# A change to a kernel

A Trainium2 kernel in raw Bass. Each change is traced through the code before it is run; then its result is given, and at the end why.

## The inputs

From the reference program:

~~~python
D_MODEL = 1024
BATCH = 1
SEQ = 256
DEPTH = 1
CHUNK = 64
Q_BLOCK = 128
HEAD_DIM = 64
N_HEADS_A = 8
N_HEADS_B = 8
N_IDX_HEADS = 8
IDX_DIM = 64
MAX_SELECTED_KEYS = 256
ROT_DIM = HEAD_DIM // 4
ROPE_THETA = 500000.0
N_EXPERTS = 32
TOP_K = 4
D_EXPERT = D_MODEL
SWIGLU_LIMIT = 7.0
SWIGLU_ALPHA = 1.702
EXPERT_BLOCK = 256
RMS_EPS = 1e-6
PROJ_WIDTHS = (N_HEADS_A * HEAD_DIM, HEAD_DIM, HEAD_DIM, N_IDX_HEADS * IDX_DIM, IDX_DIM, N_IDX_HEADS, N_HEADS_B * HEAD_DIM, N_HEADS_B * HEAD_DIM, N_HEADS_B * HEAD_DIM, D_MODEL, D_MODEL)
D_PROJ = sum(PROJ_WIDTHS)
kernel_name = 'hybrid_dsa_stickbreak_moe_block'
_drawn_inputs = setup_inputs
def setup_inputs(seed: int = 0) -> dict:
    key = jax.random.key(seed)
    ks = jax.random.split(key, 16)
    def normal(k, shape, scale):
        return jax.random.normal(k, shape, jnp.float32) * scale
    L = DEPTH
    wa = N_HEADS_A * HEAD_DIM
    wb = N_HEADS_B * HEAD_DIM
    return {
        'x': normal(ks[0], (BATCH, SEQ, D_MODEL), 1.0),
        'norm_mix_g': 1.0 + normal(ks[1], (L, D_MODEL), 0.02),
        'w_in': normal(ks[2], (L, D_MODEL, D_PROJ), D_MODEL ** -0.5),
        'q_norm_g': 1.0 + normal(ks[3], (L, HEAD_DIM), 0.02),
        'k_norm_g': 1.0 + normal(ks[4], (L, HEAD_DIM), 0.02),
        'w_proj_a': normal(ks[5], (L, wa, D_MODEL), wa ** -0.5),
        'w_proj_b': normal(ks[6], (L, wb, D_MODEL), wb ** -0.5),
        'w_out': normal(ks[7], (L, D_MODEL, D_MODEL), D_MODEL ** -0.5),
        'norm_ffn_g': 1.0 + normal(ks[8], (L, D_MODEL), 0.02),
        'w_router': normal(ks[9], (L, D_MODEL, N_EXPERTS), D_MODEL ** -0.5),
        'b_router': normal(ks[10], (L, N_EXPERTS), 0.01),
        'w_gate_up': normal(ks[11], (L, N_EXPERTS, D_MODEL, 2 * D_EXPERT), D_MODEL ** -0.5),
        'b_gate_up': normal(ks[12], (L, N_EXPERTS, 2 * D_EXPERT), 0.01),
        'w_down': normal(ks[13], (L, N_EXPERTS, D_EXPERT, D_MODEL), D_EXPERT ** -0.5),
        'b_down': normal(ks[14], (L, N_EXPERTS, D_MODEL), 0.01),
    }
def setup_inputs(seed=0):
    import zlib
    import numpy as np
    out = dict(_drawn_inputs(seed))
    spreads = {}
    factors = {'q_norm_g': 7.078, 'k_norm_g': 5.212, 'b_gate_up': 8.0, 'b_down': 8.0}
    for name, (base, spread) in spreads.items():
        noise = np.random.default_rng([zlib.crc32(name.encode()), seed]).standard_normal(out[name].shape)
        drawn = base * np.exp(spread * noise) if base else spread * noise
        out[name] = jnp.asarray(drawn.astype(out[name].dtype))
    for name, factor in factors.items():
        out[name] = (out[name] * factor).astype(out[name].dtype)
    return out
~~~

## The kernel

This version passes the check below. Parts that the changes do not touch are left out, as marked.

~~~python
from contextlib import ExitStack
import numpy as np
import concourse.bass as bass
from concourse import mybir
F32 = mybir.dt.float32
BF16 = mybir.dt.bfloat16
I32 = mybir.dt.int32
U32 = mybir.dt.uint32
ALU = mybir.AluOpType
ACT = mybir.ActivationFunctionType
AX_X = mybir.AxisListType.X
P = 128
D = 1024
KC = D // P
SEQ = 256
TB = SEQ // P
# ... lines 17 to 23 left out
THETA = 500000.0
NE = 32
# ... lines 26 to 32 stand in the diff
FF = 1024
EPS = 1e-6
LIMIT = 7.0
# ... lines 36 to 41 stand in the diff
NTM = 1224
C_ID, C_LNEG, C_ONEG, C_STRICT, C_ONES = 0, 128, 256, 384, 512
C_SLOT, C_ADM, C_CAUSAL = 640, 768, 1280
C_COS, C_SINN, C_SIN, C_E32, C_OFF = 1664, 1696, 1712, 1728, 1760
C_EYE = 1764
C_W = 1796
def shape_constants():
    c = np.zeros((P, C_W), np.float32)
    p = np.arange(P)[:, None]
    q = np.arange(P)[None, :]
    c[:, C_ID:C_ID + P] = p == q
    c[:, C_LNEG:C_LNEG + P] = -1.0 * (p >= q)
# ... lines 54 to 60 stand in the diff
        c[:, C_ADM + b * SEQ:C_ADM + (b + 1) * SEQ] = np.where(key < (t // CHUNK + 1) * CHUNK, 0.0, NEG)
    diag = np.where(p < q, 0.0, NEG)
# ... lines 63 to 76 left out
def hybrid_block(nc, x, norm_mix_g, w_in, q_norm_g, k_norm_g, w_proj_a, w_proj_b, w_out,
                 norm_ffn_g, w_router, b_router, w_gate_up, b_gate_up, w_down, b_down, consts, out):
    with ExitStack() as ctx:
        def sb(name, shape, dt=F32):
            return ctx.enter_context(nc.sbuf_tensor(name, shape, dt))
        def sem(name):
            return ctx.enter_context(nc.semaphore(name))
        ring = sb("ring", [P, 12 * 2048])
        unit = sb("unit", [P, 2, 4096])
        cst = sb("cst", [P, C_W])
        X = sb("X", [P, TB, D])
        XR = sb("XR", [P, TB, D])
        XT = sb("XT", [P, KC, SEQ])
        qkv = sb("qkv", [P, 2304])
# ... lines 91 to 93 left out
        G = sb("G", [P, KC, 2, SEQ])
        att = sb("att", [P, 2048])
        SC = att[:, 0:512].rearrange("p (b t) -> p b t", b=TB)
        MB = att[:, 512:1024].rearrange("p (b t) -> p b t", b=TB)
# ... lines 98 to 112 stand in the diff
        KBT = slot(6, 1024, 1024).rearrange("p (j t) -> p j t", j=NP2)
        QIT = slot(7, 0, 1024).rearrange("p (j t) -> p j t", j=NP2)
# ... lines 115 to 117 left out
        W2 = slot(9)
        TM = ring[:, 2048 * 10:2048 * 10 + TB * NTM].rearrange("p (b n) -> p b n", b=TB)
# ... lines 120 to 124 left out
        gm = hTf = gflat[:, 0:512]
# ... lines 126 to 130 left out
        OH = ofl[:, 256:384].rearrange("p (b s) -> p b s", b=TB)
        PG = ofl[:, 384:640].rearrange("p (b s) -> p b s", b=TB)
        RK = ofl[:, 640:704].rearrange("p (e b) -> p e b", b=TB)
        GE = ofl[:, 704:768].rearrange("p (e b) -> p e b", b=TB)
# ... lines 135 to 170 stand in the diff
        unit_in = [sem(f"unit_in{u}") for u in range(14)]
        w_full = [sem(f"w_full{s}") for s in range(PLACES)]
        own_full = [sem(f"own_full{s}") for s in range(OWN)]
        w_used = sem("w_used")
# ... lines 175 to 183 stand in the diff
        m_ti, v_ti, m_ta, v_ta = sem("m_ti"), sem("v_ti"), sem("m_ta"), sem("v_ta")
        m_sc, a_relu, v_sum = sem("m_sc"), sem("a_relu"), sem("v_sum")
        m_lg, v_lg, a_ex, v_pr = sem("m_lg"), sem("v_lg"), sem("a_ex"), sem("v_pr")
        m_pt, v_pt, m_pv, v_pv = sem("m_pt"), sem("v_pt"), sem("m_pv"), sem("v_pv")
        m_bz, a_bl, v_bs = sem("m_bz"), sem("a_bl"), sem("v_bs")
        m_bc, v_ba, a_bp, m_bv, a_bo = sem("m_bc"), sem("v_ba"), sem("a_bp"), sem("m_bv"), sem("a_bo")
        a_sig, m_mg, v_mg, m_wo = sem("a_sig"), sem("m_mg"), sem("v_mg"), sem("m_wo")
        m_lr, v_tk, a_ge, v_as, m_rk, v_rk = (sem(n) for n in ("m_lr", "v_tk", "a_ge", "v_as", "m_rk", "v_rk"))
        m_g, a_g, v_gp = sem("m_g"), sem("a_g"), sem("v_gp")
        d_oh, m_ga, d_xt, m_gu = sem("d_oh"), sem("m_ga"), sem("d_xt"), sem("m_gu")
        d_gm, a_sg, d_act, m_ht, d_ht = sem("d_gm"), sem("a_sg"), sem("d_act"), sem("m_ht"), sem("d_ht")
# ... lines 195 to 197 left out
        m_end, v_out, outs = sem("m_end"), sem("v_out"), sem("outs")
# ... lines 199 to 215 left out
        def piece_src(e, s):
            if s < 8:
                return w_gate_up[0, e, s * P:(s + 1) * P, :]
            r = (s - 8) * 2 * P
# ... lines 220 to 226 stand in the diff
        def place_of(e, s):
            if e == 0 and s >= PIECES - OWN:
                return own_place[s - (PIECES - OWN)], own_full[s - (PIECES - OWN)], 1
            r = turn_of(e, s)
            return place[r % PLACES], w_full[r % PLACES], r // PLACES + 1
# ... lines 232 to 235 left out
        def _(sp):
            for b in range(TB):
                sp.dma_start(X[:, b, :], x[0, b * P:(b + 1) * P, :]).then_inc(in_x[b], 16)
            sp.dma_start(ident, consts[:, C_ID:C_ID + P]).then_inc(in_id, 16)
# ... lines 240 to 261 stand in the diff
                    e0, s0 = (0, before) if before < PIECES - OWN else divmod(before + OWN, PIECES)
                    if s0 == 7:
                        sp.wait_ge(m_gu, e0 + 1)
                    elif s0 == PIECES - 1:
                        sp.wait_ge(m_y, e0 + 1)
                    else:
                        sp.wait_ge(w_used, e0 * (PIECES - 2) + freed(s0))
                load_piece(e, s)
            sp.wait_ge(v_pv, 2)
            sp.wait_ge(a_bo, NP2)
# ... lines 272 to 281 left out
            sp.wait_ge(v_mg, KC)
            load_piece(0, 11)
            sp.wait_ge(y_zero, 1)
            for hf in range(2):
                sp.dma_start(ysb[64 * hf:64 * hf + NE, :], b_down[0, :, hf * 512:(hf + 1) * 512]).then_inc(in_bd, 16)
            sp.wait_ge(m_wo, 4)
            for s in range(2, 6):
                load_piece(0, s)
            for s in range(4, 7):
# ... lines 291 to 297 stand in the diff
                    load_after_release(e, s)
            sp.wait_ge(v_rk, 1)
            most = sp.value_load(CNT[0:1, 0:1], min_val=0, max_val=SEQ)
            with sp.If(most > SLOTS):
                sp.wait_ge(m_y, BREAK)
                with sp.Fori(0, NE) as e:
                    sp.wait_ge(o_pe, e * (6 * OB) + 1)
                    for s in range(PIECES):
                        dst = place[s] if s < 8 else place[s].rearrange("p (k n) -> p k n", k=2)
                        sp.dma_start(dst, piece_src(e, s)).then_inc(o_full, 16)
                sp.wait_ge(o_pe, NE * 6 * OB + 1)
            for e in range(BREAK, NE):
                for s in range(PIECES):
# ... lines 311 to 317 stand in the diff
            nc.gpsimd.memset(mhalf[:, :], -0.5).then_inc(p_half, 1)
            pool.dma_start(qg[:, 0, :], q_norm_g.partition_broadcast(P)[:, 0, :]).then_inc(in_v, 16)
            pool.dma_start(qg[:, 1, :], k_norm_g.partition_broadcast(P)[:, 0, :]).then_inc(in_v, 16)
            pool.dma_start(br[:, :], b_router.partition_broadcast(P)[:, 0, :]).then_inc(in_v, 16)
            nc.gpsimd.memset(ONEB[:, :], 1.0).then_inc(bias_ok, 1)
            nc.gpsimd.memset(zero[:, :], 0.0).then_inc(z_ok, 1)
            def inverse_root(n, count):
                pool.wait_ge(v_ms, count)
                nc.gpsimd.tensor_tensor(sm[:, 40:40 + n], sm[:, 20:20 + n], mhalf[:, 0:n], ALU.pow).then_inc(p_rt, 1)
# ... lines 327 to 350 stand in the diff
            nhalf = [0]
            def half_bank():
# ... lines 353 to 356 left out
            def close_half(ins):
                ins.then_inc(m_half, 1)
                nhalf[0] += 1
            def token_half(u, b, n):
                if b == 0:
                    pe.wait_ge(unit_in[u], 16 * len(units[u]))
                bank = half_bank()
# ... lines 364 to 367 left out
            def column_half(u, hf):
                if hf == 0:
                    pe.wait_ge(unit_in[u], 16)
                bank = half_bank()
# ... lines 372 to 401 left out
            def head_products(qT, kT, b, base, nk):
                for j in range(NP2):
                    for r in range(2):
                        h = slice(64 * r, 64 * r + 64)
                        if nk == SEQ:
                            dst = Ap[:, 2 * r + j // 2, (j % 2) * SEQ:(j % 2 + 1) * SEQ]
                        else:
                            dst = Ap[:, base + r, j * P:(j + 1) * P]
                        last = mm(dst, qT[h, j, b * P:(b + 1) * P], kT[h, 0:nk], start=True, stop=True)
                return last
            def b_logits(p):
# ... lines 413 to 417 left out
                for r in range(2):
                    h = slice(64 * r, 64 * r + 64)
                    last = mm(Bp[:, r, SEQ:384], KBT[h, p, P:SEQ], QBT[h, p, P:SEQ], start=False, stop=False,
                              skip_group_check=True)
                last.then_inc(m_bz, 1)
            def b_sums(p):
                pe.wait_ge(v_bs, p + 1)
                for r in range(2):
                    mm(Bp[:, r, 0:384], lneg, SPt[:, r, :], start=False, stop=False, skip_group_check=True)
                    last = mm(Bp[:, r, P:SEQ], oneg, SPt[:, r, SEQ:384], start=False, stop=True,
                              skip_group_check=True)
                last.then_inc(m_bc, 1)
            def b_values(p):
                pe.wait_ge(a_bp, p + 1)
                for r in range(2):
                    c = slice((2 * p + r) * HD, (2 * p + r + 1) * HD)
                    mm(Bp[64 * r:64 * r + 64, 0, 0:SEQ], VBt[:, 0, c], ET[:, r, 0:SEQ], start=True, stop=False,
                       skip_group_check=True)
# ... lines 436 to 503 left out
            for c in range(KC):
# ... lines 505 to 508 left out
                for ab, (u, o) in enumerate(((10, OAT), (11, OBT))):
                    pe.wait_ge(unit_in[u], 16)
                    for j in range(NP2):
# ... lines 512 to 573 stand in the diff
                              w[:, q * 512:(q + 1) * 512], start=False, stop=k == KC - 1, skip_group_check=True)
                return last
# ... lines 576 to 579 left out
            def down(w, s):
                for half in range(2):
                    k = 2 * s + half
                    for hf in range(2):
                        last = mm(Yps[64 * hf:64 * hf + 64, :], hT[:, k % 4, k // 4, :],
                                  w[:, half * 1024 + hf * 512:][:, 0:512], start=k == 0, stop=k == KC - 1,
                                  skip_group_check=True)
# ... lines 587 to 590 left out
            def scatter(b, stop=False):
                for hf in range(2):
                    h = slice(64 * hf, 64 * hf + 64)
                    last = mm(Ap[:, 2 * b + hf, :], GT[h, b * P:(b + 1) * P], ysb[h, :],
                              start=False, stop=stop, skip_group_check=True)
                return last
            def piece(e, s):
                at, full, fills = place_of(e, s)
# ... lines 599 to 605 stand in the diff
                pe.wait_ge(a_gt, e + 1)
                for b in range(TB):
                    scatter(b)
            def overflow():
                with pe.Fori(0, NE) as e:
                    with pe.Fori(0, OB) as j:
                        n = e * OB + j
                        pe.wait_ge(o_dve, n * 5 + 1)
                        gather(Tps).then_inc(o_pe, 1)
                        pe.wait_ge(o_dve, n * 5 + 2)
                        pe.wait_ge(o_full, e * (PIECES * 16) + PIECES * 16)
# ... lines 617 to 630 left out
                        last.then_inc(o_pe, 1)
            def expert(e):
# ... lines 633 to 642 stand in the diff
                    pe.wait_ge(a_y, e)
# ... lines 644 to 655 left out
                pe.wait_ge(d_ht, e + 1)
# ... lines 657 to 668 stand in the diff
                overflow()
            gather_expert(BREAK)
# ... lines 671 to 677 left out
        def _(dve):
            V = nc.vector
            chain = [0]
            def link(ins):
                chain[0] += 1
                ins.then_inc(v_chain, 1)
                dve.wait_ge(v_chain, chain[0])
            def rsqrt(ss, n, width, count):
                v, y, t = (sm[:, i:i + n] for i in (20, 40, 60))
                V.tensor_scalar(v, ss, 1.0 / width, EPS, ALU.mult, ALU.add).then_inc(v_ms, 1)
                dve.wait_ge(p_rt, count)
                link(V.tensor_tensor(t, y, y, ALU.mult))
                link(V.tensor_tensor(t, t, v, ALU.mult))
                link(V.tensor_scalar(t, t, -0.5, 1.5, ALU.mult, ALU.add))
                link(V.tensor_tensor(y, y, t, ALU.mult))
                return y
# ... lines 694 to 710 left out
            for b in range(TB):
                V.tensor_scalar(XR[:, b, :], X[:, b, :], y[:, b:b + 1], None, ALU.mult).then_inc(v_xr, 1)
            dve.wait_ge(a_gn, 1)
            dve.wait_ge(m_xt, 2)
# ... lines 715 to 720 stand in the diff
            link(rotate(qi9, 9))
            for b in range(TB):
                last = V.tensor_copy(KD[:, b, 0:P].rearrange("p (r d) -> p r d", r=2),
                                     TM[:, b:b + 1, KI:KI + HD].to_broadcast([P, 2, HD]))
# ... lines 725 to 802 left out
            V.tensor_copy(KAT[:, :], Bp[:, 0, 0:SEQ]).then_inc(v_ta, 1)
# ... lines 804 to 806 left out
            mask_logits(1, SEQ, Ap[:, :, :].rearrange("p a (j s) -> p (a j) s", j=2), 1)
            b_argument(0)
            select_keys(0, P)
# ... lines 810 to 816 stand in the diff
            out_of_bank(m_pv, 1, OAT[:, :, P:SEQ], Ap[:, 0, :].rearrange("p (j q) -> p j q", j=NP2), v_pv)
            mask_logits(0, P, Ap[:, 2:4, :].rearrange("p a (j s) -> p (a j) s", j=NP2), 2)
# ... lines 819 to 823 left out
            for c in range(KC):
# ... lines 825 to 827 left out
                link(V.tensor_tensor(gc, gc, Pp[:, c % 2, :], ALU.mult))
# ... lines 829 to 890 stand in the diff
                    last = V.tensor_scalar(PG[:, b, :], slots, rank[:, b:b + 1], gate[:, b:b + 1], ALU.is_equal,
                                           ALU.mult)
# ... lines 893 to 902 stand in the diff
                    dve.wait_ge(m_gt, e)
# ... lines 904 to 910 stand in the diff
                V.tensor_scalar(gm, Gps, LIMIT, None, ALU.min).then_inc(d_gm, 1)
                V.tensor_scalar(u1, Ups, LIMIT, -LIMIT, ALU.min, ALU.max).then_inc(d_loc, 1)
                dve.wait_ge(d_loc, e * 2 + 1)
                V.scalar_tensor_tensor(out=tu, in0=u1, scalar=1.0, in1=gm, op0=ALU.add, op1=ALU.mult)\
# ... lines 915 to 917 left out
                V.tensor_tensor(actb, tu, sg, ALU.mult).then_inc(d_act, 1)
# ... lines 919 to 921 left out
            def overflow():
                dve.wait_ge(m_gt, BREAK)
                with dve.Fori(0, NE) as e:
                    with dve.Fori(0, OB) as j:
# ... lines 926 to 944 left out
                        V.tensor_tensor(actb, tu, sg, ALU.mult).then_inc(o_dve, 1)
                        dve.wait_ge(o_pe, n * 6 + 4)
                        V.tensor_copy(hTf, Yps).then_inc(o_dve, 1)
            def expert(e):
                spread_expert(e)
                if e + 1 < NE and e + 1 != BREAK:
                    select_expert(e + 1)
                swiglu_expert(e)
# ... lines 953 to 962 stand in the diff
            select_expert(BREAK)
            take_expert(BREAK)
            for e in range(BREAK, NE):
# ... lines 966 to 972 stand in the diff
            A = nc.scalar.activation
            nh = [0]
            def evacuate(*parts):
                act.wait_ge(m_half, nh[0] + 1)
                bank = Pp[:, nh[0] % 2, :]
                for i, (dst, a, n, scale) in enumerate(parts):
                    src = bank[:, a:a + n]
                    if len(dst.shape) == 3:
                        src = src.rearrange("p (j t) -> p j t", t=dst.shape[2])
                    ins = A(dst, src, ACT.Copy, scale=scale)
                ins.then_inc(a_half, 1)
                nh[0] += 1
            act.dma_start(gst[0:KC, :], norm_mix_g[0].rearrange("(k p) -> k p", p=P)).then_inc(in_g, 16)
            act.dma_start(gst[KC:2 * KC, :], norm_ffn_g[0].rearrange("(k p) -> k p", p=P)).then_inc(in_g, 16)
# ... lines 987 to 1002 stand in the diff
                act.wait_ge(m_sc, count)
                A(W1[:, 0:n], Ap[:, 0:n // 512, :].rearrange("p a n -> p (a n)"), ACT.Relu).then_inc(a_relu, 1)
            def b_log(p):
                act.wait_ge(m_bz, p + 1)
                A(ET, Bp[:, :, 0:384], ACT.Abs).then_inc(a_chain, 1)
                act.wait_ge(a_chain, 2 * p + 1)
                A(ET, ET, ACT.Exp, scale=-1.0).then_inc(a_chain, 1)
                act.wait_ge(a_chain, 2 * p + 2)
                A(ET, ET, ACT.Ln, bias=1.0).then_inc(a_bl, 1)
# ... lines 1012 to 1056 left out
            act.wait_ge(a_half, nh[0])
            for i in range(4):
# ... lines 1059 to 1071 stand in the diff
                act.wait_ge(d_gm, e + 1)
                A(sg, gm, ACT.Sigmoid, scale=ALPHA).then_inc(a_sg, 1)
                act.wait_ge(m_gt, e + 1)
                A(GT, Gps[:, 0:SEQ], ACT.Copy).then_inc(a_gt, 1)
                act.wait_ge(m_y, e + 1)
                A(ysb, Yps, ACT.Copy).then_inc(a_y, 1)
            def overflow():
                with act.Fori(0, NE) as e:
                    with act.Fori(0, OB) as j:
                        n = e * OB + j
                        act.wait_ge(o_dve, n * 5 + 3)
                        A(sg, gm, ACT.Sigmoid, scale=ALPHA).then_inc(o_act, 1)
                        act.wait_ge(o_pe, n * 6 + 5)
# ... lines 1085 to 1093 stand in the diff
            for e in range(BREAK, NE):
                expert(e)
_INS = ["x", "norm_mix_g", "w_in", "q_norm_g", "k_norm_g", "w_proj_a", "w_proj_b", "w_out", "norm_ffn_g",
        "w_router", "b_router", "w_gate_up", "b_gate_up", "w_down", "b_down"]
# ... lines 1098 to 1110 left out
~~~

## The check

Each version is built for the chip and then run in the instruction-level simulator with its race detector on. The run must end, and the outputs must be finite and agree with the reference within bounds. A version can fail by a data race, a semaphore race, a deadlock, NaN or inf, wrong values, a read of memory that it has not written, or a refusal by the build. The simulator fills memory that was never written with NaN and refuses most reads of bytes that still belong to an earlier tile.

## Change 1, to the kernel above

~~~diff
--- before.py
+++ after.py
@@ -26,7 +26,7 @@
 TOPK = 4
 SLOTS = 64
 PIECES = 12
-PLACES = 18
+PLACES = 19
 OWN = 2
 BREAK = 16
 OB = SEQ // SLOTS - 1
@@ -36,6 +36,7 @@
 ALPHA = 1.702
 NEG = -1e30
 TAKEN = -3e38
+NEVER = 3e38
 HSCALE = HD ** -0.5
 QA, KA, VA, QI, KI, WI = 0, 512, 576, 640, 1152, 1216
 QB, KB, VB, GA, GB = 1224, 1736, 2248, 2760, 3784
@@ -54,7 +55,7 @@
     c[:, C_ONEG:C_ONEG + P] = -1.0
     c[:, C_STRICT:C_STRICT + P] = p < q
     c[:, C_ONES:C_ONES + P] = 1.0
-    c[:, C_SLOT:C_SLOT + P] = np.arange(P)[None, :] % SLOTS
+    c[:, C_SLOT:C_SLOT + P] = np.arange(P)[None, :] % SLOTS + 1
     for b in range(TB):
         t = b * P + p
         key = np.arange(SEQ)[None, :]
@@ -98,15 +99,17 @@
         OAT = att[:, 1024:2048].rearrange("p (j t) -> p j t", j=NP2)
         OBT = sb("OBT", [P, NP2, SEQ])
         bias3 = sb("bias3", [3 * NE, 2 * FF], BF16)
+        BG = XR[:, :, :].rearrange("p b n -> p (b n)")
         zero = sb("zero", [1, P + 512], BF16)
         WR = sb("WR", [P, KC, NE])
         gst = sb("gst", [2 * KC, P])
         gains = sb("gains", [P, 2 * KC])
-        g_mix, g_ffn = gains[:, 0:KC], gains[:, KC:2 * KC]
+        g_mix, g_neg = gains[:, 0:KC], gains[:, KC:2 * KC]
         mhalf = sb("mhalf", [P, 18])
         qg = sb("qg", [P, 2, HD])
         br = sb("br", [P, NE])
         sm = sb("sm", [P, 160])
+        nrm = sm[:, 62:64]
         def slot(s, a=0, n=2048):
             return ring[:, 2048 * s + a:2048 * s + a + n]
         QBT = slot(6, 0, 1024).rearrange("p (j t) -> p j t", j=NP2)
@@ -135,36 +138,34 @@
         rkc, gtc = ofl[:, 768:770], ofl[:, 770:772]
         obf = OBT[:, :, :].rearrange("p j t -> p (j t)")
         xT = obf[:, 0:512].rearrange("p (k s) -> p k s", k=KC)
-        EQ = obf[:, 0:256].rearrange("p (b k e) -> p b k e", b=TB, k=TOPK)
-        GQ = obf[:, 256:512].rearrange("p (b k e) -> p b k e", b=TB, k=TOPK)
         LGT = obf[:, 512:576].rearrange("p (b e) -> p b e", b=TB)
         M8 = obf[:, 576:592].rearrange("p (b k) -> p b k", b=TB)
-        IXF = obf[:, 592:608].rearrange("p (b k) -> p b k", b=TB)
-        G4 = obf[:, 608:616].rearrange("p (b k) -> p b k", b=TB)
-        AS = obf[:, 616:680].rearrange("p (b e) -> p b e", b=TB)
-        GPAD = obf[:, 680:936].rearrange("p (b e) -> p b e", b=TB)
-        I8 = sb("I8", [P, TB, 8], U32)
+        MRK = obf[:, 592:656].rearrange("p (b e) -> p b e", b=TB)
+        EX = obf[:, 656:720].rearrange("p (b e) -> p b e", b=TB)
+        GPAD = obf[:, 720:976].rearrange("p (b e) -> p b e", b=TB)
+        AS = sb("AS", [P, TB, NE], BF16)
+        tab = sb("tab", [P, 2, P], BF16)
+        before, every = tab[:, 0, :], tab[:, 1, :]
         CNT = sb("CNT", [P, 1], I32)
         SELE = sb("SELE", [3 * NE, SLOTS], BF16)
         ONEB = sb("ONEB", [3 * NE, SLOTS], BF16)
         ident = cst[:, C_ID:C_ID + P]
         lneg = cst[:, C_LNEG:C_LNEG + P]
         oneg = cst[:, C_ONEG:C_ONEG + P]
-        strict = cst[:, C_STRICT:C_STRICT + P]
-        ones = cst[:, C_ONES:C_ONES + P]
+        strict_ones = cst[:, C_STRICT:C_STRICT + 2 * P].rearrange("p (a q) -> p a q", a=2)
         slots = cst[:, C_SLOT:C_SLOT + P]
         adm = cst[:, C_ADM:C_ADM + TB * SEQ].rearrange("p (b s) -> p b s", b=TB)
         causal = cst[:, C_CAUSAL:C_CAUSAL + 384]
         cosd = cst[:, C_COS:C_COS + TB * ROT].rearrange("p (b r) -> p b r", b=TB)
         sinn = cst[:, C_SINN:C_SINN + TB * RH].rearrange("p (b r) -> p b r", b=TB)
         sinp = cst[:, C_SIN:C_SIN + TB * RH].rearrange("p (b r) -> p b r", b=TB)
-        e32 = cst[:, C_E32:C_E32 + NE]
         off = cst[:, C_OFF:C_OFF + 4]
         eye3 = cst[0:3 * NE, C_EYE:C_EYE + NE]
         Pp = ctx.enter_context(nc.psum_tensor("Pp", [P, 2, 512], F32))
         Ap = ctx.enter_context(nc.psum_tensor("Ap", [P, 4, 512], F32))
         Bp = ctx.enter_context(nc.psum_tensor("Bp", [P, 2, 512], F32))
         Gps, Ups, Yps, Tps = Pp[:, 0, :], Pp[:, 1, :], Bp[:, 0, :], Bp[:, 1, :]
+        Rps = Bp[:, 0, 0:3 * NE].rearrange("p (z e) -> p z e", z=3)
         in_c, in_id, in_v, in_b, in_r = (sem(n) for n in ("in_c", "in_id", "in_v", "in_b", "in_r"))
         z_ok, y_zero, in_bd = sem("z_ok"), sem("y_zero"), sem("in_bd")
         in_x = [sem(f"in_x{b}") for b in range(TB)]
@@ -175,9 +176,10 @@
         v_chain = sem("v_chain")
         a_chain = sem("a_chain")
         g_chain = sem("g_chain")
-        bias_ok = sem("bias_ok")
+        bias_ok, a_bsp, v_bsp = sem("bias_ok"), sem("a_bsp"), sem("v_bsp")
         in_g, p_half, m_gn, a_gn = sem("in_g"), sem("p_half"), sem("m_gn"), sem("a_gn")
         a_sq, v_ms, p_rt, v_xr = sem("a_sq"), sem("v_ms"), sem("p_rt"), sem("v_xr")
+        g_tab, g_wr, v_hs = sem("g_tab"), sem("g_wr"), sem("v_hs")
         m_xt, a_xt, v_xt = sem("m_xt"), sem("a_xt"), sem("v_xt")
         m_half, a_half = sem("m_half"), sem("a_half")
         v_roti, v_rota = sem("v_roti"), sem("v_rota")
@@ -220,7 +222,7 @@
             return w_down[0, e, r:r + 2 * P, :].rearrange("(k p) n -> p k n", p=P)
         place = [slot(s) for s in range(12)] + [
             unit[:, 1, 0:2048], unit[:, 1, 2048:4096], unit[:, 0, 0:2048], unit[:, 0, 2048:4096],
-            qkv[:, 0:2048], XT[:, :, :].rearrange("p k t -> p (k t)")]
+            qkv[:, 0:2048], XT[:, :, :].rearrange("p k t -> p (k t)"), BG]
         own_place = [att[:, :], gflat[:, 2048:4096]]
         def turn_of(e, s):
             return s if e == 0 else PIECES * e + s - OWN
@@ -240,22 +242,27 @@
             def load_unit(u):
                 for dst, src in units[u]:
                     sp.dma_start(dst, src).then_inc(unit_in[u], 16)
+            def load_piece(e, s):
+                at, full, _ = place_of(e, s)
+                dst = at if s < 8 else at.rearrange("p (k n) -> p k n", k=2)
+                sp.dma_start(dst, piece_src(e, s)).then_inc(full, 16)
             for u in range(11):
                 if u >= 3:
                     sp.wait_ge(m_half, 4 if u == 3 else 2 if u == 4 else 2 * (u - 1))
                 load_unit(u)
                 if u == 0:
                     sp.dma_start(cst[:, P:], consts[:, P:]).then_inc(in_c, 16)
+                if u == 2:
+                    sp.wait_ge(m_xt, 2)
+                    for s in range(3):
+                        sp.dma_start(BG[32 * s:32 * s + 32, :], b_gate_up[0]).then_inc(in_b, 16)
                 if u == 3:
-                    for s in range(3):
-                        sp.dma_start(W2[32 * s:32 * s + 32, :], b_gate_up[0]).then_inc(in_b, 16)
                     sp.dma_start(WR[:, :, :], w_router[0].rearrange("(k p) n -> p k n", p=P)).then_inc(in_r, 16)
                 if u >= 5 and u < 8:
                     load_unit(u + 6)
-            def load_piece(e, s):
-                at, full, _ = place_of(e, s)
-                dst = at if s < 8 else at.rearrange("p (k n) -> p k n", k=2)
-                sp.dma_start(dst, piece_src(e, s)).then_inc(full, 16)
+                if u == 8:
+                    sp.wait_ge(bias_ok, 2)
+                    load_piece(1, 8)
             def load_after_release(e, s):
                 before = turn_of(e, s) - PLACES
                 if before >= 0:
@@ -291,7 +298,7 @@
                 load_piece(1, s)
             sp.wait_ge(m_lr, TB)
             load_piece(1, 7)
-            for s in range(8, PIECES):
+            for s in range(9, PIECES):
                 load_after_release(1, s)
             for e in range(2, BREAK):
                 for s in range(PIECES):
@@ -311,7 +318,7 @@
                     load_after_release(e, s)
             for b in range(TB):
                 sp.wait_ge(v_out, b + 1)
-                sp.dma_start(out[0, b * P:(b + 1) * P, :], XR[:, b, :]).then_inc(outs, 16)
+                sp.dma_start(out[0, b * P:(b + 1) * P, :], X[:, b, :]).then_inc(outs, 16)
             sp.wait_ge(outs, 32)
         @block.gpsimd
         def _(pool):
@@ -327,24 +334,16 @@
             pool.wait_ge(p_half, 1)
             inverse_root(2, 1)
             inverse_root(18, 2)
-            pool.wait_ge(in_b, 48)
-            n = 0
-            for j in range(3):
-                for q in range(j, 3):
-                    r = slice(32 * q, 32 * q + 32)
-                    if j:
-                        nc.gpsimd.tensor_tensor(W2[r, :], W2[r, :], bias3[r, :], ALU.subtract).then_inc(g_chain, 1)
-                        n += 1
-                        pool.wait_ge(g_chain, n)
-                    ins = nc.gpsimd.tensor_copy(bias3[r, :], W2[r, :])
-                    if q == 2 and j == 2:
-                        ins.then_inc(bias_ok, 1)
-                    else:
-                        ins.then_inc(g_chain, 1)
-                        n += 1
-                        pool.wait_ge(g_chain, n)
-            inverse_root(1, 3)
-            inverse_root(1, 4)
+            pool.wait_ge(in_c, 16)
+            nc.gpsimd.tensor_copy(tab[:, :, :], strict_ones).then_inc(g_tab, 1)
+            pool.wait_ge(in_r, 16)
+            pool.wait_ge(a_gn, 2)
+            nc.gpsimd.tensor_tensor(WR[:, :, :], WR[:, :, :], g_neg.unsqueeze(2).to_broadcast([P, KC, NE]), ALU.mult)\
+                .then_inc(g_wr, 1)
+            for b in range(TB):
+                pool.wait_ge(v_ms, 3 + b)
+                nc.gpsimd.tensor_tensor(sm[:, 40 + b:41 + b], sm[:, 20 + b:21 + b], mhalf[:, 0:1], ALU.pow)\
+                    .then_inc(p_rt, 1)
         @block.tensor
         def _(pe):
             mm, tr = nc.tensor.matmul, nc.tensor.transpose
@@ -512,62 +511,81 @@
                         last = mm(Pp[:, c % 2, ab * SEQ:(ab + 1) * SEQ], urows(u)[:, j, c * P:(c + 1) * P],
                                   o[:, j, :], start=j == 0, stop=j == NP2 - 1)
                 last.then_inc(m_mg, 1)
-            def out_projection(b, hf):
-                for c in range(KC):
+            def out_projection(b, hf, c0=0, c1=KC):
+                for c in range(c0, c1):
                     if b == 0 and hf == 0:
                         pe.wait_ge(v_mg, c + 1)
                         if c % 4 == 0:
                             pe.wait_ge(unit_in[12 + c // 4], 16)
                     last = mm(Ap[:, 2 * b + hf, :], XT[:, c, b * P:(b + 1) * P],
                               urows(12 + c // 4)[:, c % 4, hf * 512:(hf + 1) * 512], start=c == 0, stop=c == KC - 1)
-                last.then_inc(m_wo, 1)
-            def turn_h(b):
-                for i in range(2):
-                    pe.wait_ge(v_xr, 3 + 2 * b + i)
-                    for k in range(4 * i, 4 * i + 4):
-                        last = tr(Ap[:, 2 * b + i, (k % 4) * P:(k % 4 + 1) * P], XR[:, b, k * P:(k + 1) * P], ident)
-                    last.then_inc(m_xt, 1)
-            def router_products(b):
-                for k in range(KC):
-                    if k == 0:
-                        pe.wait_ge(v_xt, 5 + b)
-                    if k == 4:
-                        pe.wait_ge(a_xt, 8 + 4 * b)
+                if c1 == KC:
+                    last.then_inc(m_wo, 1)
+            def turn_h(b, i):
+                pe.wait_ge(v_hs, 2 * b + i + 1)
+                bank = Bp[:, i, :] if b == 0 else Ap[:, i, :]
+                for k in range(4 * i, 4 * i + 4):
+                    last = tr(bank[:, (k % 4) * P:(k % 4 + 1) * P], X[:, b, k * P:(k + 1) * P], ident)
+                last.then_inc(m_xt, 1)
+            def router_products(b, i):
+                pe.wait_ge(a_xt, 5 + 2 * b + i)
+                for k in range(4 * i, 4 * i + 4):
                     last = mm(Pp[:, 0, b * NE:(b + 1) * NE], XT[:, k, b * P:(b + 1) * P], WR[:, k, :],
-                              start=k == 0, stop=k == KC - 1)
-                last.then_inc(m_lr, 1)
-            pe.wait_ge(in_r, 16)
+                              start=k == 0, stop=k == KC - 1, skip_group_check=True)
+                if i == 1:
+                    last.then_inc(m_lr, 1)
             out_projection(0, 0)
             out_projection(0, 1)
+            turn_h(0, 0)
             out_projection(1, 0)
-            turn_h(0)
-            out_projection(1, 1)
-            router_products(0)
-            turn_h(1)
-            router_products(1)
-            pe.wait_ge(z_ok, 1)
-            for bank in range(4):
-                mm(Ap[:, bank, :], zero[:, 0:P], zero[:, P:], start=True, stop=False, skip_group_check=True)
-            pe.wait_ge(v_as, TB)
-            mm(Pp[:, 1, 0:NE], strict, AS[:, 0, :], start=True, stop=True)
-            mm(Pp[:, 1, NE:2 * NE], ones, AS[:, 0, :], start=True, stop=False)
-            mm(Pp[:, 1, NE:2 * NE], strict, AS[:, 1, :], start=False, stop=True)
-            mm(Pp[:, 1, 2 * NE:3 * NE], ones, AS[:, 0, :], start=True, stop=False)
-            mm(Pp[:, 1, 2 * NE:3 * NE], ones, AS[:, 1, :], start=False, stop=True).then_inc(m_rk, 1)
-            pe.wait_ge(v_gp, TB)
-            for b in range(TB):
-                last = tr(Bp[:, 0, b * P:(b + 1) * P], GPAD[:, b, :], ident)
-            last.then_inc(m_g, 1)
-            def gather(out_bank):
-                for k in range(KC):
-                    for b in range(TB):
-                        last = mm(out_bank[:, k * SLOTS:(k + 1) * SLOTS], XR[:, b, k * P:(k + 1) * P], OH[:, b, :],
-                                  start=b == 0, stop=b == 1)
+            turn_h(0, 1)
+            out_projection(1, 1, 0, 4)
+            pe.wait_ge(g_wr, 1)
+            router_products(0, 0)
+            router_products(0, 1)
+            turn_h(1, 0)
+            out_projection(1, 1, 4, KC)
+            pe.wait_ge(g_tab, 1)
+            pe.wait_ge(v_as, 1)
+            mm(Rps[:, 0, :], before, AS[:, 0, :], start=True, stop=True, skip_group_check=True).then_inc(m_rk, 1)
+            router_products(1, 0)
+            turn_h(1, 1)
+            def gather_block(out_bank, b, k0, k1):
+                for k in range(k0, k1):
+                    last = mm(out_bank[:, k * SLOTS:(k + 1) * SLOTS], X[:, b, k * P:(k + 1) * P], OH[:, b, :],
+                              start=b == 0 and k == 0, stop=b == 1, skip_group_check=True)
                 return last
             def biases():
                 for q in range(4):
                     mm((Gps, Ups)[q // 2][64 * (q % 2):64 * (q % 2) + 64, :], SELE[:, :],
                        bias3[:, q * 512:(q + 1) * 512], start=True, stop=False, skip_group_check=True)
+            pe.wait_ge(d_oh, 1)
+            gather_block(Tps, 0, 0, 4)
+            router_products(1, 1)
+            mm(Rps[:, 1, :], every, AS[:, 0, :], start=False, stop=False, skip_group_check=True)
+            mm(Rps[:, 2, :], every, AS[:, 0, :], start=False, stop=False, skip_group_check=True)
+            gather_block(Tps, 0, 4, KC)
+            pe.wait_ge(v_as, 2)
+            mm(Rps[:, 1, :], before, AS[:, 1, :], start=False, stop=True, skip_group_check=True).then_inc(m_rk, 1)
+            mm(Rps[:, 2, :], every, AS[:, 1, :], start=False, stop=True, skip_group_check=True).then_inc(m_rk, 1)
+            pe.wait_ge(z_ok, 1)
+            for bank in range(4):
+                mm(Ap[:, bank, :], zero[:, 0:P], zero[:, P:], start=True, stop=False, skip_group_check=True)
+            pe.wait_ge(bias_ok, 2)
+            biases()
+            pe.wait_ge(d_oh, 2)
+            gather_block(Tps, 1, 0, KC).then_inc(m_ga, 1)
+            def turn_first_gates():
+                pe.wait_ge(v_gp, 1)
+                for b in range(TB):
+                    last = tr(Yps[:, b * P:(b + 1) * P], GPAD[:, b, :], ident)
+                last.then_inc(m_g, 1)
+            def gather(out_bank):
+                for k in range(KC):
+                    for b in range(TB):
+                        last = mm(out_bank[:, k * SLOTS:(k + 1) * SLOTS], X[:, b, k * P:(k + 1) * P], OH[:, b, :],
+                                  start=b == 0, stop=b == 1)
+                return last
             def gate_up(w, k):
                 for q in range(4):
                     last = mm((Gps, Ups)[q // 2][64 * (q % 2):64 * (q % 2) + 64, :], xT[:, k, :],
@@ -599,7 +617,7 @@
                 pe.wait_ge(full, fills * 16)
                 return at
             def gather_expert(e):
-                pe.wait_ge(d_oh, e + 1)
+                pe.wait_ge(d_oh, e + 2)
                 gather(Tps).then_inc(m_ga, 1)
             def scatter_expert(e):
                 pe.wait_ge(a_y, e + 1)
@@ -633,10 +651,12 @@
                 pe.wait_ge(d_xt, e + 1)
                 if e:
                     pe.wait_ge(a_gt, e)
-                biases()
+                    biases()
                 for k in range(KC):
                     last = gate_up(piece(e, k), k)
                     last.then_inc(m_gu if k == KC - 1 else w_used, 1)
+                if e == 0:
+                    turn_first_gates()
                 if e + 1 < NE and e + 1 != BREAK:
                     gather_expert(e + 1)
                 if e:
@@ -657,12 +677,10 @@
                 for s in range(4):
                     last = down(piece(e, 8 + s), s)
                     last.then_inc(m_y if s == 3 else w_used, 1)
-            pe.wait_ge(bias_ok, 2)
-            pe.wait_ge(v_rk, 1)
-            gather_expert(0)
             for e in range(BREAK):
                 expert(e)
             scatter_expert(BREAK - 1)
+            pe.wait_ge(v_rk, 1)
             most = pe.value_load(CNT[0:1, 0:1], min_val=0, max_val=SEQ)
             with pe.If(most > SLOTS):
                 pe.sem_inc(o_pe, 1)
@@ -715,6 +733,12 @@
             for k in range(4, KC):
                 V.tensor_scalar(XT[:, k, :], Ap[:, k // 2, (k % 2) * SEQ:(k % 2 + 1) * SEQ], g_mix[:, k:k + 1], None,
                                 ALU.mult).then_inc(v_xt, 1)
+            dve.wait_ge(a_bsp, 1)
+            for q in (1, 2):
+                r = slice(32 * q, 32 * q + 32)
+                V.tensor_tensor(BG[r, :], BG[r, :], bias3[r, :], ALU.subtract).then_inc(v_bsp, 1)
+            dve.wait_ge(a_bsp, 2)
+            V.tensor_tensor(BG[64:96, :], BG[64:96, :], bias3[64:96, :], ALU.subtract).then_inc(v_bsp, 1)
             dve.wait_ge(a_half, 4)
             dve.wait_ge(in_c, 16)
             qi9 = TM[:, :, QI:QI + 9 * HD].rearrange("p b (h d) -> p b h d", h=9)
@@ -810,7 +834,6 @@
             b_softplus(1)
             normalise(SEQ, 1)
             b_argument(1)
-            dve.wait_ge(bias_ok, 2)
             out_of_bank(m_pt, 1, W2, Ap[:, :, :].rearrange("p a n -> p (a n)"), v_pt)
             b_softplus(2)
             b_argument(2)
@@ -829,62 +852,77 @@
                 V.tensor_tensor(XT[:, c, :], G[:, c, 0, :], G[:, c, 1, :], ALU.add).then_inc(v_mg, 1)
             dve.wait_ge(v_mg, KC)
             V.memset(GPAD, 0.0)
+            dve.wait_ge(bias_ok, 1)
+            V.tensor_scalar(SELE[:, :], ONEB[:, :], eye3[:, 0:1], None, ALU.mult)
             V.memset(ysb, 0.0).then_inc(y_zero, 1)
             def add_residual(b, hf):
                 dve.wait_ge(m_wo, 2 * b + hf + 1)
                 h = X[:, b, hf * 512:(hf + 1) * 512]
-                link(V.tensor_tensor(h, h, Ap[:, 2 * b + hf, :], ALU.add))
-                link(V.tensor_tensor_reduce(XR[:, b, hf * 512:(hf + 1) * 512], h, h, 1.0, 0.0, ALU.mult, ALU.add,
-                                            sm[:, hf:hf + 1]))
-            def norm_h(b):
-                link(V.tensor_tensor(sm[:, 2:3], sm[:, 0:1], sm[:, 1:2], ALU.add))
-                y = rsqrt(sm[:, 2:3], 1, D, 3 + b)
-                for hf in range(2):
-                    h = slice(hf * 512, (hf + 1) * 512)
-                    V.tensor_scalar(XR[:, b, h], X[:, b, h], y, None, ALU.mult).then_inc(v_xr, 1)
-            def gain_h(b):
-                dve.wait_ge(m_xt, 3 + 2 * b)
-                V.tensor_tensor(XT[:, 0:4, b * P:(b + 1) * P], Ap[:, 2 * b, :].rearrange("p (k t) -> p k t", k=4),
-                                g_ffn[:, 0:4].unsqueeze(2).to_broadcast([P, 4, P]), ALU.mult).then_inc(v_xt, 1)
+                V.tensor_tensor(h, h, Ap[:, 2 * b + hf, :], ALU.add).then_inc(v_hs, 1)
+                dve.wait_ge(v_hs, 2 * b + hf + 1)
+            def sum_squares(b, hf):
+                h = X[:, b, hf * 512:(hf + 1) * 512]
+                link(V.tensor_tensor_reduce(gm, h, h, 1.0, 0.0, ALU.mult, ALU.add, sm[:, 2 * b + hf:2 * b + hf + 1]))
+            def guard_sum(b):
+                link(V.tensor_scalar(sm[:, 2 * b:2 * b + 1], sm[:, 2 * b:2 * b + 1], EPS * D, None, ALU.add))
+            def mean_square(b):
+                V.tensor_scalar(sm[:, 20 + b:21 + b], sm[:, 2 * b + 1:2 * b + 2], sm[:, 2 * b:2 * b + 1], 1.0 / D, ALU.add,
+                                ALU.mult).then_inc(v_ms, 1)
+            def root_correction(b):
+                v, y, t = (sm[:, i + b:i + b + 1] for i in (20, 40, 60))
+                dve.wait_ge(p_rt, 3 + b)
+                link(V.scalar_tensor_tensor(out=t, in0=y, scalar=y, in1=v, op0=ALU.mult, op1=ALU.mult))
+                link(V.scalar_tensor_tensor(out=nrm[:, b:b + 1], in0=t, scalar=-3.0, in1=y, op0=ALU.add, op1=ALU.mult))
             def route(b):
                 dve.wait_ge(m_lr, b + 1)
-                link(V.tensor_tensor(LGT[:, b, :], Pp[:, 0, b * NE:(b + 1) * NE], br[:, :], ALU.add))
+                link(V.scalar_tensor_tensor(out=LGT[:, b, :], in0=Pp[:, 0, b * NE:(b + 1) * NE], scalar=nrm[:, b:b + 1],
+                                            in1=br[:, :], op0=ALU.mult, op1=ALU.add))
                 link(V.max(M8[:, b, :], LGT[:, b, :]))
-                V.tensor_scalar(G4[:, b, :], M8[:, b, 0:TOPK], M8[:, b, 0:1], None, ALU.subtract).then_inc(v_tk, 1)
-                link(V.max_index(I8[:, b, :], M8[:, b, :], LGT[:, b, :]))
-                link(V.tensor_copy(IXF[:, b, :], I8[:, b, :]))
-                link(V.tensor_tensor(EQ[:, b], e32.unsqueeze(1).to_broadcast([P, TOPK, NE]),
-                                     IXF[:, b, 0:TOPK].unsqueeze(2).to_broadcast([P, TOPK, NE]), ALU.is_equal))
-                V.tensor_reduce(AS[:, b, :], EQ[:, b].rearrange("p k e -> p e k"), AX_X, ALU.add).then_inc(v_as, 1)
+                link(V.memset(M8[:, b, TOPK:8], NEVER))
+                link(V.match_replace(MRK[:, b, :], M8[:, b, :], LGT[:, b, :], TAKEN))
+                V.tensor_scalar(AS[:, b, :], MRK[:, b, :], -2e38, None, ALU.is_lt).then_inc(v_as, 1)
+                V.tensor_scalar(EX[:, b, :], LGT[:, b, :], M8[:, b, 0:1], None, ALU.subtract).then_inc(v_tk, 1)
+                dve.wait_ge(v_as, b + 1)
+            def rank_block(b):
+                dve.wait_ge(m_rk, b + 1)
+                link(V.scalar_tensor_tensor(out=RK[:, :, b], in0=Rps[:, b, :], scalar=1.0, in1=AS[:, b, :],
+                                            op0=ALU.add, op1=ALU.mult))
+            def select_block(b, rank):
+                return V.tensor_scalar(OH[:, b, :], slots[:, 0:SLOTS], rank, nrm[:, b:b + 1], ALU.is_equal, ALU.mult)
+            def gates(b):
                 dve.wait_ge(a_ge, b + 1)
-                link(V.tensor_reduce(sm[:, 4 + b:5 + b], G4[:, b, :], AX_X, ALU.add))
+                link(V.tensor_tensor_reduce(EX[:, b, :], EX[:, b, :], AS[:, b, :], 1.0, 0.0, ALU.mult, ALU.add,
+                                            sm[:, 4 + b:5 + b]))
                 link(V.reciprocal(sm[:, 6 + b:7 + b], sm[:, 4 + b:5 + b]))
-                link(V.tensor_tensor(GQ[:, b], EQ[:, b], G4[:, b, :].unsqueeze(2).to_broadcast([P, TOPK, NE]),
-                                     ALU.mult))
-                link(V.tensor_reduce(GPAD[:, b, 0:NE], GQ[:, b].rearrange("p k e -> p e k"), AX_X, ALU.add))
-                link(V.tensor_scalar(GPAD[:, b, 0:NE], GPAD[:, b, 0:NE], sm[:, 6 + b:7 + b], None, ALU.mult))
-                V.tensor_copy(GPAD[:, b, 64:64 + NE], GPAD[:, b, 0:NE])
-                V.tensor_copy(GE[:, :, b], GPAD[:, b, 0:NE]).then_inc(v_gp, 1)
+                V.tensor_scalar(GPAD[:, b, 0:NE], EX[:, b, :], sm[:, 6 + b:7 + b], None, ALU.mult)
+                V.tensor_scalar(GPAD[:, b, 64:64 + NE], EX[:, b, :], sm[:, 6 + b:7 + b], None, ALU.mult)
+                return V.tensor_scalar(GE[:, :, b], EX[:, b, :], sm[:, 6 + b:7 + b], None, ALU.mult)
             add_residual(0, 0)
+            sum_squares(0, 0)
+            guard_sum(0)
             add_residual(0, 1)
-            norm_h(0)
+            sum_squares(0, 1)
+            mean_square(0)
             add_residual(1, 0)
-            gain_h(0)
+            sum_squares(1, 0)
+            guard_sum(1)
+            root_correction(0)
+            route(0)
             add_residual(1, 1)
-            norm_h(1)
-            route(0)
-            gain_h(1)
+            rank_block(0)
+            select_block(0, RK[:, 0, 0:1]).then_inc(d_oh, 1)
+            sum_squares(1, 1)
+            mean_square(1)
+            root_correction(1)
             route(1)
-            dve.wait_ge(m_rk, 1)
-            link(V.scalar_tensor_tensor(out=LGT, in0=Pp[:, 1, 0:TB * NE].rearrange("p (b e) -> p b e", b=TB),
-                                        scalar=1.0, in1=AS, op0=ALU.add, op1=ALU.mult))
-            link(V.tensor_scalar(RK.rearrange("p e b -> p b e"), LGT, -1.0, None, ALU.add))
-            link(V.tensor_reduce(sm[:, 150:151], Pp[:, 1, 2 * NE:3 * NE], AX_X, ALU.max))
+            rank_block(1)
+            select_block(1, RK[:, 0, 1:2]).then_inc(d_oh, 1)
+            dve.wait_ge(m_rk, 3)
+            link(V.tensor_reduce(sm[:, 150:151], Rps[:, 2, :], AX_X, ALU.max))
             V.tensor_copy(CNT[:, 0:1], sm[:, 150:151]).then_inc(v_rk, 1)
-            dve.wait_ge(v_rk, 1)
             def select_slots(rank):
                 for b in range(TB):
-                    last = V.tensor_scalar(OH[:, b, :], slots[:, 0:SLOTS], rank[:, b:b + 1], None, ALU.is_equal)
+                    last = select_block(b, rank[:, b:b + 1])
                 return last
             def spread_gates(rank, gate):
                 for b in range(TB):
@@ -893,10 +931,9 @@
                 return last
             def take_tokens():
                 return V.tensor_tensor(xT, Tps.rearrange("p (k s) -> p k s", k=KC),
-                                       g_ffn[:, :].unsqueeze(2).to_broadcast([P, KC, SLOTS]), ALU.mult)
+                                       g_neg[:, :].unsqueeze(2).to_broadcast([P, KC, SLOTS]), ALU.mult)
             def select_expert(e):
-                if e:
-                    dve.wait_ge(m_ga, e)
+                dve.wait_ge(m_ga, e)
                 select_slots(RK[:, e, :]).then_inc(d_oh, 1)
             def spread_expert(e):
                 if e:
@@ -904,7 +941,8 @@
                 spread_gates(RK[:, e, :], GE[:, e, :]).then_inc(d_pg, 1)
             def take_expert(e):
                 dve.wait_ge(m_ga, e + 1)
-                V.tensor_scalar(SELE[:, :], ONEB[:, :], eye3[:, e:e + 1], None, ALU.mult)
+                if e:
+                    V.tensor_scalar(SELE[:, :], ONEB[:, :], eye3[:, e:e + 1], None, ALU.mult)
                 take_tokens().then_inc(d_xt, 1)
             def swiglu_expert(e):
                 dve.wait_ge(m_gu, e + 1)
@@ -953,10 +991,14 @@
                 if e + 1 < NE and e + 1 != BREAK:
                     take_expert(e + 1)
                 turned_expert(e)
-            select_expert(0)
             take_expert(0)
+            for b in range(TB):
+                last = gates(b)
+            last.then_inc(v_gp, 1)
+            dve.wait_ge(v_gp, 1)
             for e in range(BREAK):
                 expert(e)
+            dve.wait_ge(v_rk, 1)
             most = dve.value_load(CNT[0:1, 0:1], min_val=0, max_val=SEQ)
             with dve.If(most > SLOTS):
                 overflow()
@@ -966,7 +1008,7 @@
                 expert(e)
             for b in range(TB):
                 dve.wait_ge(m_end, b + 1)
-                V.tensor_tensor(XR[:, b, :], X[:, b, :], Ap[:, 2 * b:2 * b + 2, :].rearrange("p a n -> p (a n)"),
+                V.tensor_tensor(X[:, b, :], X[:, b, :], Ap[:, 2 * b:2 * b + 2, :].rearrange("p a n -> p (a n)"),
                                 ALU.add).then_inc(v_out, 1)
         @block.scalar
         def _(act):
@@ -987,16 +1029,27 @@
             act.wait_ge(in_x[0], 16)
             A(XR[:, 0, :], X[:, 0, :], ACT.Square, accum_out=sm[:, 0:1]).then_inc(a_sq, 1)
             act.wait_ge(m_gn, 1)
-            A(gains[:, :], Bp[:, 1, 0:2 * KC], ACT.Copy).then_inc(a_gn, 1)
-            act.wait_ge(a_gn, 1)
+            A(g_mix, Bp[:, 1, 0:KC], ACT.Copy).then_inc(a_gn, 1)
+            A(g_neg, Bp[:, 1, KC:2 * KC], ACT.Copy, scale=-0.5).then_inc(a_gn, 1)
+            act.wait_ge(a_gn, 2)
             act.wait_ge(m_xt, 1)
             for k in range(4):
                 A(XT[:, k, :], Ap[:, k // 2, (k % 2) * SEQ:(k % 2 + 1) * SEQ], ACT.Copy,
                   scale=g_mix[:, k:k + 1]).then_inc(a_xt, 1)
-            for b in range(TB):
-                evacuate((TM[:, b, QI:QI + 512], 0, 512, HSCALE))
-            for b in range(TB):
+            def evacuate_keys(b):
                 evacuate((TM[:, b, KI:KI + 72], 0, 72, 1.0), (TM[:, b, KA:KA + 128], 72, 128, 1.0))
+            evacuate((TM[:, 0, QI:QI + 512], 0, 512, HSCALE))
+            act.wait_ge(in_b, 48)
+            A(bias3[:, :], BG[0:3 * NE, :], ACT.Copy).then_inc(a_bsp, 1)
+            evacuate((TM[:, 1, QI:QI + 512], 0, 512, HSCALE))
+            act.wait_ge(v_bsp, 2)
+            A(bias3[64:96, :], BG[64:96, :], ACT.Copy).then_inc(a_bsp, 1)
+            evacuate_keys(0)
+            A(bias3[32:64, :], BG[32:64, :], ACT.Copy).then_inc(a_bsp, 1)
+            evacuate_keys(1)
+            act.wait_ge(a_bsp, 3)
+            act.wait_ge(v_bsp, 3)
+            A(bias3[64:96, :], BG[64:96, :], ACT.Copy).then_inc(bias_ok, 1)
             for b in range(TB):
                 evacuate((TM[:, b, QA:QA + 512], 0, 512, 1.0))
             def relu(b, n, count):
@@ -1059,13 +1112,14 @@
                 gi = G[:, 2 * i:2 * i + 2, :, :].rearrange("p c r t -> p (c r t)")
                 A(gi, gi, ACT.Sigmoid).then_inc(a_sig, 1)
             for b in range(TB):
-                act.wait_ge(m_xt, 4 + 2 * b)
-                for k in range(4, KC):
-                    A(XT[:, k, b * P:(b + 1) * P], Ap[:, 2 * b + 1, (k % 4) * P:(k % 4 + 1) * P], ACT.Copy,
-                      scale=g_ffn[:, k:k + 1]).then_inc(a_xt, 1)
+                for i in range(2):
+                    act.wait_ge(m_xt, 3 + 2 * b + i)
+                    bank = Bp[:, i, :] if b == 0 else Ap[:, i, :]
+                    A(XT[:, 4 * i:4 * i + 4, b * P:(b + 1) * P], bank.rearrange("p (k t) -> p k t", k=4), ACT.Copy)\
+                        .then_inc(a_xt, 1)
             for b in range(TB):
                 act.wait_ge(v_tk, b + 1)
-                A(G4[:, b, :], G4[:, b, :], ACT.Exp).then_inc(a_ge, 1)
+                A(EX[:, b, :], EX[:, b, :], ACT.Exp).then_inc(a_ge, 1)
             act.wait_ge(m_g, 1)
             A(GT, Bp[:, 0, 0:SEQ], ACT.Copy).then_inc(a_g, 1)
             def expert(e):
@@ -1085,9 +1139,9 @@
                         A(ysb, Yps, ACT.Copy).then_inc(o_act, 1)
                         act.wait_ge(o_pe, n * 6 + 6)
                         A(GT, Gps[:, 0:SEQ], ACT.Copy).then_inc(o_act, 1)
-            act.wait_ge(v_rk, 1)
             for e in range(BREAK):
                 expert(e)
+            act.wait_ge(v_rk, 1)
             most = act.value_load(CNT[0:1, 0:1], min_val=0, max_val=SEQ)
             with act.If(most > SLOTS):
                 overflow()
~~~

### Trace

1. The diff in order:
 - `PLACES` 18 to 19, `NEVER`, and slot constants that now run 1..64.
 - `BG` is a view of `XR`; `g_neg` replaces `g_ffn`; `nrm` is `sm[:, 62:64]`.
 - The `obf` views are re-cut (`MRK`, `EX`, `GPAD`); `AS` and `tab` are new bf16 tensors; `Rps` is Bp bank 0, columns 0:96; `place[18]` is `BG`.
 - New semaphores `a_bsp`, `v_bsp`, `g_tab`, `g_wr`, `v_hs`.
 - SP loads the biases into `BG` after `m_xt` 2 and piece (1,8) after `bias_ok` 2; the output leaves from `X`.
 - Pool drops the bias split, builds `tab`, scales `WR`.
 - PE interleaves output projection, turns, router, ranks and the first gather.
 - DVE and ACT split the biases; DVE has new residual, norm, route, rank and gate code.
 - ACT scales `g_neg`, copies turned tokens whole, and exponentiates `EX`.

2. Is `BG` safe over `XR`? The first phase makes two `m_xt` increments, since later waits begin at 3, and PE reads `XR` before them. SP executes `sp.wait_ge(m_xt, 2)` before the three loads. `XR` is not named afterwards except as `BG`. Closed by that wait.

3. Bias split. ACT copies 96 rows (`a_bsp` 1). DVE subtracts rows 32:64 and 64:96 (`v_bsp` 1, 2). ACT waits 2 and copies 64:96 (`a_bsp` 2). DVE waits 2 and subtracts again (`v_bsp` 3). ACT copies 32:64 (`a_bsp` 3), waits for both 3s, then copies 64:96 with `bias_ok`. The rows hold high, middle and low parts. Both DVE inputs start in the same quadrant, so the Trainium skill's Vector hang condition does not arise. ACT's interleaved evacuations need only `m_half` 1..4, and the DVE work they depend on precedes its bias block. No cycle.

4. Can `dve.wait_ge(bias_ok, 1)` be met by ACT instead of Pool's `ONEB` memset? Pool's memset precedes its `pow` in program order. The `pow` leads through `p_rt`, `v_xr`, `m_xt`, `in_b` to ACT's increment. The Trainium skill says each Pool core starts an instruction after finishing its share of the previous one, and completion needs all cores, so the `pow` cannot complete before the memset. The first increment is always Pool's.

5. Piece (1,8): turn 12 + 8 - 2 = 18, place 18, fill 1. `bias_ok` 2 means Pool's memset and ACT's last `BG` read are done; ACT had waited for `v_bsp` 3 and `a_bsp` 3. Piece (1,9) has turn 19, so `before` is 0 and piece (0,0) must be freed. The loop starting at 9 agrees. At (2,0) turn 22 waits for turn 3. No deadlock.

6. Values. `t = y*y*v` and `nrm = (t-3)*y` give -2 times the refined reciprocal root; `g_neg` is -0.5 times the gain. Their product is right for logits (`WR` scaled by Pool after `a_gn` 2) and for tokens (`OH` scaled by `nrm`, then `take_tokens`). `guard_sum` adds EPS*D before division by D. In `route`, `M8[4:8]` becomes 3e38, which matches no logit, so four entries become -3e38 and test below -2e38. `RK` is (rank+1)*AS: unselected tokens hold 0, outside slots 1..64. The gate divisor is the sum of the four selected exponentials. The overflow block's slot arithmetic is left out.

7. `sm` addresses: sums 0..3, gates 4..7, `v` 20..21, `y` 40..41, `t` 60..61, `nrm` 62..63. There is no overlap among these live values. `gm` as scratch covers G chunk 0, last read before `dve.wait_ge(v_mg, KC)`. `GPAD` ends at 976 of 1024, and `OBT` is finished by that same wait.

8. XT during interleaving. ACT writes columns 0:128 after `m_xt` 3, behind both `out_projection(0, *)`. After `turn_h(1, 0)`, it writes chunks 0:4 of columns 128:256 while PE still reads chunks 4:8. The upper chunks wait for `m_xt` 6, after `out_projection(1, 1, 4, KC)`. Disjoint, then ordered.

9. Bank reuse. `turn_h(1, i)` writes Ap banks 0 and 1, read by DVE before `v_hs` 1 and 2. Bp banks 0 and 1 are read by ACT up to `a_xt` 5 and 6, which `router_products(0, *)` waits for. Zeroing Ap follows `a_xt` 8 and `v_hs` 4. `biases()` in Pp follows `v_as` 2, hence both logit reads.

10. Accumulation bits in Bp bank 0. The first rank matmul has `start=True`, clearing the bank's bits; `Rps[:, 1, :]` and `Rps[:, 2, :]` then use `start=False` and overwrite first, add second. In bank 1, of `gather_block`'s matmuls only the k=0, b=0 one clears bits. Both match the Trainium skill's PSUM idiom of one clear followed by groups on disjoint columns.

11. Are DVE's reads of `Rps` ordered against PE's writes of that bank? First trip: `rank_block(0)` waits for `m_rk` 1. PE next writes bank 0 only after `pe.wait_ge(d_oh, 1)`, and that increment comes from `select_block(0)`, after the linked read. Ordered.

12. Second trip. PE, after `v_as` 2, issues `mm(Rps[:, 1, :], before, AS[:, 1, :], ...)` with `m_rk` reaching 2, and directly after it `mm(Rps[:, 2, :], every, AS[:, 1, :], ...)` reaching 3. There is no wait between them. DVE's `rank_block(1)` executes `dve.wait_ge(m_rk, 2)` and reads `in0=Rps[:, 1, :]`. That wait covers only the first matmul. `dve.wait_ge(m_rk, 3)` comes after `select_block(1)`, too late for this read.

13. Could anything else order them? PE's next wait tied to DVE is `d_oh` 2, later than the third rank matmul. The columns differ, 32:64 against 64:96, but all 96 lie in one 2 KiB bank and both accesses cover all four quadrants. The Trainium skill (PSUM) says TensorE writing while VectorE reads one bank and quadrant collides even at disjoint columns, and asks for a semaphore by bank. This pair has none.

14. The final trip is ordered: the maximum over `Rps[:, 2, :]` waits for `m_rk` 3, and `turn_first_gates` writes Yps only after `v_gp`, behind that read on DVE.

15. Remaining places. `turn_first_gates` comes after gate_up of expert 0; ACT copies GT before its first expert sigmoid, which leads to `turn_act`, the next write of Yps, so Yps is not overwritten early. `gather_expert(1)` waits for `d_oh` 3, which `select_expert(1)` supplies after `m_ga` 1. The `v_rk` waits now stand before each `value_load`. New SBUF is 128 bytes of `AS` and 512 of `tab` less 64 of `I8`; the whole total cannot be formed from the printed lines.

16. The bank conflict in step 12 is the one fault found. It lies on every run's path, though its overlap in time is short, so a detector that compares only bytes, or only actual overlap, could miss it. Values and semaphore counts otherwise hold. The forecast is a data race on Bp bank 0 between `rank_block(1)` and the last rank matmul.

Verdict before the run: it fails with a data race (chance of passing: 32 in 100).

### Result

The version failed with a data race.

~~~text
PsumBankConflict: PSUM bank conflict (core 0): DVE READ(Bp) and the earlier PE WRITE(Bp) both use PSUM bank 6, partitions 0-31, and nothing orders them: the earlier instruction is PE instruction #544 and engine DVE is only synchronized with PE instructions through #543.
Prior Instruction I-1608 :  PE Matmult out=[dt.float32@Bp_set+64:[[1024, 128], [1, 32]]] in=[dt.bfloat16@AS_set+32:[[64, 128], [1, 32]], dt.bfloat16@tab_set+128:[[256, 128], [1, 128]]] start_tensor_calc=False stop_tensor_calc=True tile_size=(128, 128) tile_position=(0, 0)  update:S[m_rk]++1
Current Instruction I-5292 : DVE TensorScalarPtr wait:S[m_rk]>=2 out=[dt.float32@cst_set+1409:[[1796, 128], [2, 32]]] in=[dt.float32@Bp_set+32:[[1024, 128], [1, 32]], 1, dt.bfloat16@AS_set+32:[[64, 128], [1, 32]]] op0=AluOpType.add reverse0=False op1=AluOpType.mult reverse1=False apply_transpose=False is_tensor_scalar_addr=False is_scalar_tensor_tensor=True is_tensor_tensor_scan=False negate_second_output=False  update:S[v_chain]++1
~~~

## Trying a fix

Step 12 found this. The `PE WRITE(Bp)` is I-1608, the `Bp_set+64` matmul that takes `m_rk` to 3. The `DVE READ(Bp)` is I-5292 at `Bp_set+32`, released by `S[m_rk]>=2`. `rank_block(1)` must wait for 3.

~~~diff
--- before.py
+++ after.py
@@ -885,5 +885,5 @@
                 dve.wait_ge(v_as, b + 1)
             def rank_block(b):
-                dve.wait_ge(m_rk, b + 1)
+                dve.wait_ge(m_rk, 2 * b + 1)
                 link(V.scalar_tensor_tensor(out=RK[:, :, b], in0=Rps[:, b, :], scalar=1.0, in1=AS[:, b, :],
                                             op0=ALU.add, op1=ALU.mult))
~~~

The counts become 1 and 3, so both reads of `Rps` follow every write of the bank issued so far. The third increment needs only `v_as` 2, which `route(1)` gives before `rank_block(1)`, so no deadlock arises, and `dve.wait_ge(m_rk, 3)` stays harmless. No space is added. The remaining risk is a later fault that this one hid, in the gates, the first expert or the left-out lines; the printed counts there agree. Chance of passing: 77 in 100.

The patched version passed the check.

The run confirms that waiting for `m_rk` 3 in `rank_block(1)` removes the reported conflict, and it shows no hidden second fault; the patched version was not run on a chip. The patch cures the fault and gives up only the overlap of that read with the last rank matmul. Moving `dve.wait_ge(m_rk, 3)` up before `rank_block(1)` would mend it too.

## Why change 1 failed

The deciding rule is the Trainium skill's (PSUM): TensorE writing while VectorE reads the same bank and quadrant collides even at disjoint columns, so the order must be kept by bank and quadrant, not by the bytes used. Before the change the last of the five rank matmuls alone raised the semaphore, and DVE waited for it ahead of its first read.

On a chip the same missing order could raise `PSUM_COLLISION` and spoil the ranks read; whether the two overlap in a given run is not run.

The trace in hindsight. Steps 12 and 13 decided it, and both hold: step 12 names the pair and step 13 rules out any other order. The result settles step 15's doubt about space, since the version built and ran. It also settles step 16's doubt about the detector: the checker reports by bank and by missing order. Steps 2, 6 and 9 lean partly on left-out lines: the earlier `m_xt` increments and `XR` readers, the overflow block, and the earlier readers of Bp. The patched version leaves those parts of the change as they are and passes the check. No second fault was named.

To carry over. When several matmul results share one PSUM bank and are signalled one by one, check that the wait before each VectorE or ScalarE access to that bank covers every matmul that PE can still be running in the same bank and quadrant, not only the one that writes the columns used.
